# A change to a kernel

A Trainium2 kernel in Tile for eight cores. Each change is traced through the code before it is run; then its result is given, and at the end why.

## The inputs

From the reference program:

~~~python
D_MODEL = 1024
BATCH = 1
SEQ = 2048
DEPTH = 1
N_ATTN_HEADS = 4
ATTN_HEAD_DIM = 64
ATTN_V_DIM = 2 * ATTN_HEAD_DIM
ATTN_WIDTH = N_ATTN_HEADS * ATTN_V_DIM
LRU_WIDTH = D_MODEL - ATTN_WIDTH
LRU_BLOCKS = 8
LRU_BLOCK_DIM = LRU_WIDTH // LRU_BLOCKS
LRU_CONV_WIDTH = 4
LRU_CONV_LEFT = 2
LRU_C = 8.0
N_DIRECTIONS = 2
IN_WIDTH = 3 * ATTN_WIDTH + 2 * LRU_WIDTH
D_FF = 2816
FFN_CONV_WIDTH = 3
FFN_CONV_LEFT = (FFN_CONV_WIDTH - 1) // 2
Q_BLOCK = 128
NORM_EPS = 1e-6
kernel_name = "hymba_diffattn_rglru_convglu_encoder"
_drawn_inputs = setup_float32
def setup_float32(seed: int = 0) -> dict:
    key = jax.random.key(0)
    ks = jax.random.split(key, 24)
    f32 = jnp.float32
    def nrm(k, shape, scale):
        return jax.random.normal(k, shape, f32) * scale
    a0 = jax.random.uniform(ks[12], (DEPTH, N_DIRECTIONS, LRU_WIDTH), f32, 0.9, 0.999)
    s0 = a0 ** (1.0 / LRU_C)
    lru_lambda = jnp.log(s0) - jnp.log1p(-s0)
    return {
        "x": jax.random.normal(ks[0], (BATCH, SEQ, D_MODEL), f32),
        "attn_norm_g": 1.0 + nrm(ks[1], (DEPTH, D_MODEL), 0.02),
        "w_in": nrm(ks[2], (DEPTH, D_MODEL, IN_WIDTH), D_MODEL ** -0.5),
        "lambda_q1": nrm(ks[3], (DEPTH, ATTN_HEAD_DIM), 0.1),
        "lambda_k1": nrm(ks[4], (DEPTH, ATTN_HEAD_DIM), 0.1),
        "lambda_q2": nrm(ks[5], (DEPTH, ATTN_HEAD_DIM), 0.1),
        "lambda_k2": nrm(ks[6], (DEPTH, ATTN_HEAD_DIM), 0.1),
        "subln_g": 1.0 + nrm(ks[7], (DEPTH, ATTN_V_DIM), 0.02),
        "lru_conv_w": nrm(ks[8], (DEPTH, LRU_CONV_WIDTH, LRU_WIDTH), LRU_CONV_WIDTH ** -0.5),
        "lru_conv_b": nrm(ks[9], (DEPTH, LRU_WIDTH), 0.02),
        "lru_w_a": nrm(ks[10], (DEPTH, N_DIRECTIONS, LRU_BLOCKS, LRU_BLOCK_DIM, LRU_BLOCK_DIM), LRU_BLOCK_DIM ** -0.5),
        "lru_b_a": nrm(ks[11], (DEPTH, N_DIRECTIONS, LRU_WIDTH), 0.1),
        "lru_w_x": nrm(ks[13], (DEPTH, N_DIRECTIONS, LRU_BLOCKS, LRU_BLOCK_DIM, LRU_BLOCK_DIM), LRU_BLOCK_DIM ** -0.5),
        "lru_b_x": nrm(ks[14], (DEPTH, N_DIRECTIONS, LRU_WIDTH), 0.1),
        "lru_lambda": lru_lambda,
        "w_out": nrm(ks[15], (DEPTH, D_MODEL, D_MODEL), D_MODEL ** -0.5),
        "ffn_norm_g": 1.0 + nrm(ks[16], (DEPTH, D_MODEL), 0.02),
        "w_up": nrm(ks[17], (DEPTH, D_MODEL, 2 * D_FF), D_MODEL ** -0.5),
        "ffn_conv_w": nrm(ks[18], (DEPTH, FFN_CONV_WIDTH, 2 * D_FF), FFN_CONV_WIDTH ** -0.5),
        "ffn_conv_b": nrm(ks[19], (DEPTH, 2 * D_FF), 0.02),
        "w_down": nrm(ks[20], (DEPTH, D_FF, D_MODEL), D_FF ** -0.5),
        "final_norm_g": 1.0 + nrm(ks[21], (D_MODEL,), 0.02),
    }
def setup_float32(seed=0):
    import zlib
    import numpy as np
    out = dict(_drawn_inputs(seed))
    spreads = {}
    factors = {'lambda_q1': 3.932,
     'lambda_k1': 2.854,
     'lambda_q2': 8.0,
     'subln_g': 5.196,
     'lru_b_a': 5.804,
     'lru_b_x': 4.545,
     'ffn_norm_g': 4.282,
     'ffn_conv_b': 4.373,
     'final_norm_g': 2.746}
    for name, (base, spread) in spreads.items():
        noise = np.random.default_rng([zlib.crc32(name.encode()), seed]).standard_normal(out[name].shape)
        drawn = base * np.exp(spread * noise) if base else spread * noise
        out[name] = __import__('jax').numpy.asarray(drawn.astype(out[name].dtype))
    for name, factor in factors.items():
        out[name] = (out[name] * factor).astype(out[name].dtype)
    return out
def setup_inputs():
    return {k: jnp.asarray(v).astype(jnp.bfloat16) for k, v in setup_float32(0).items()}
~~~

## The kernel

This version passes the check below.

~~~python
import numpy as np
import ml_dtypes
import concourse.bass as bass
import concourse.tile as tile
from concourse import mybir
BF = mybir.dt.bfloat16
F32 = mybir.dt.float32
AF = mybir.ActivationFunctionType
ALU = mybir.AluOpType
AX = mybir.AxisListType
GROUPS = [list(range(8))]
EPS = 1e-6
D = 1024
S = 2048
DFF = 2816
KB = 1024
def input_shard_spec():
    ch = ("core_a", "core_b", "hbm")
    return {
        "lru_conv_w": (None, None, ch),
        "lru_conv_b": (None, ch),
        "lru_w_a": (None, None, ch, None, None),
        "lru_b_a": (None, None, ch),
        "lru_w_x": (None, None, ch, None, None),
        "lru_b_x": (None, None, ch),
        "lru_lambda": (None, None, ch),
    }
def _tables():
    bf = ml_dtypes.bfloat16
    t = np.arange(S)
    hi, lo = (t // 128) * 128.0, (t % 128) * 1.0
    one, zero = np.ones(S), np.zeros(S)
    aug = np.zeros((8, 3, 5, S), np.float32)
    corr = np.zeros((8, 128, 128), np.float32)
    sc = np.zeros((8, 4), np.float32)
    j = np.arange(128)[:, None]
    i = np.arange(128)[None, :]
    for r in range(8):
        c = 8.0 * 2.0 ** (-2 * (r // 2 + 1))
        aug[r, 0] = np.stack([-c * hi, -c * lo, one, one, zero])
        aug[r, 1] = -aug[r, 0]
        aug[r, 1, 2:4] = -1.0
        aug[r, 2] = np.stack([one, one, c * hi, c * lo, one])
        corr[r] = -2.0 * c * np.maximum(j - i, 0)
        sc[r] = [1.0 - r % 2, -(r % 2), 0.0 if r == 0 else 1.0, 0.0 if r == 7 else 1.0]
    return aug.astype(bf), corr.astype(bf), sc
def kernel(tc, ins, outs):
    nc = tc.nc
    with tc.tile_pool(name="sb", bufs=1) as sb, tc.tile_pool(
        name="ps", bufs=1, space=bass.MemoryType.PSUM
    ) as ps:
        ET = mybir.EngineType
        with tc.manual_schedule(engines={ET.PE, ET.Activation, ET.DVE, ET.Pool, ET.SP}):
            _body(tc, nc, ins, outs, sb, ps)
def _body(tc, nc, ins, outs, sb, ps):
    pe, act, dve, pool, sp = nc.tensor, nc.scalar, nc.vector, nc.gpsimd, nc.sync
    cnt = [0]
    def T(shape, dt, off, name):
        cnt[0] += 1
        n = f"{name}_{cnt[0]}"
        return sb.tile(shape, dt, offset=off, name=n, tag=n)
    def P(shape, bank, name, dt=F32):
        cnt[0] += 1
        n = f"{name}_{cnt[0]}"
        return ps.tile(shape, dt, offset=bank * 2048, name=n, tag=n)
    cur = [0]
    def C(shape, dt, name):
        size = int(np.prod(shape[1:])) * (2 if dt == BF else 4)
        size = (size + 31) // 32 * 32
        t = T(shape, dt, cur[0], name)
        cur[0] += size
        return t
    pid = nc.partition_id()
    aug_np, corr_np, sc_np = _tables()
    id_d = nc.inline_tensor(np.eye(128).astype(ml_dtypes.bfloat16), name="id_tab")
    aug_d = nc.inline_tensor(aug_np, name="aug_tab")
    sc_d = nc.inline_tensor(sc_np, name="sc_tab")
    ct_d = nc.inline_tensor(corr_np, name="corr_tab")
    halo_d = nc.dram_tensor("halo_rows", [8, 2, D], BF)
    ident_t = C([128, 128], BF, "ident")
    corr_t = C([128, 128], BF, "corr")
    ident, corr = ident_t[:], corr_t[:]
    ident2t = C([128, 64], BF, "ident2t")
    eps = C([128, 2], F32, "eps")
    sct = C([128, 4], F32, "sct")
    gatt = C([128, 8], BF, "gatt")
    gatt32 = C([128, 8], F32, "gatt32")
    gffn = C([128, 8], BF, "gffn")
    gffn32 = C([128, 8], F32, "gffn32")
    gsub = C([128, 1], BF, "gsub")
    gsub32 = C([128, 1], F32, "gsub32")
    gfin = C([128, D], BF, "gfin")
    cwr = C([44, 4, 128], BF, "cwr")
    cw32 = C([128, 4, 44], F32, "cw32")
    lpar = C([128, 8], BF, "lpar")
    lpar32 = C([128, 8], F32, "lpar32")
    kk = C([128, 6], F32, "kk")
    wga = C([64, 2, 64], BF, "wga")
    wgx = C([64, 2, 64], BF, "wgx")
    dg = C([64, 4, 128], BF, "dg")
    lq = C([128, 4, 64], BF, "lq")
    lp = C([128, 2, 64], F32, "lp")
    ls = C([128, 4], F32, "ls")
    fac = C([128, 1], F32, "fac")
    ssq = C([128, 4], F32, "ssq")
    mhalf = C([128, 4], F32, "mhalf")
    rs = C([128, 16], F32, "rs")
    rso = C([128, 8], F32, "rso")
    fss = C([128, 8], F32, "fss")
    hcol = C([128, 8, 2], BF, "hcol")
    O_WOUT = 9 * KB
    assert cur[0] <= O_WOUT, cur[0]
    O_WUP = O_WOUT + 16 * KB
    O_WDN = O_WUP + 88 * KB
    O_R = O_WDN + 44 * KB
    cur[0] = O_R
    rQ = C([69, 8, 512], BF, "rQ")
    QR = C([69, 8, 256], BF, "QR")
    V = C([128, 16, 129], BF, "V")
    O_PT = cur[0]
    cur[0] += 6 * KB
    oS = [C([128, 8, 128], BF, "oS") for _ in range(2)]
    cS = [C([128, 8, 128], BF, "cS") for _ in range(2)]
    yr = C([128, 4, 256], BF, "yr")
    O_YSD = cur[0]
    ysd = C([64, 8, 256], BF, "ysd")
    xm = C([128, 2, D], BF, "xm")
    O_X2 = cur[0]
    x2 = C([128, 2, D], F32, "x2")
    O_TMP = cur[0]
    rX = T([64, 8, 512], BF, O_X2, "rX")
    win = T([128, 8, 2560], BF, O_WUP, "win")
    o = O_WUP + 44 * KB
    hT = T([128, 8, 256], BF, o, "hT")
    xs = T([128, 2, D], BF, o + 4 * KB, "xs")
    junk = T([128, 2, D], BF, o + 8 * KB, "junk")
    sV = T([128, 8, 2, 129], BF, o + 12 * KB, "sV")
    o = O_WUP + 66 * KB
    sX = T([64, 8, 512], BF, o, "sX")
    sQ = T([64, 8, 512], BF, o + 8 * KB, "sQ")
    x = ins["x"]
    w_in = ins["w_in"]
    for d in range(2):
        hs = slice(64 * d, 64 * d + 64)
        act.dma_start(out=lpar[hs, 7:8], in_=ins["lru_lambda"][:, d, :].rearrange("o c -> c o"))
    sp.dma_start(out=ident, in_=id_d[:, :])
    for t in range(2):
        sp.dma_start(out=xm[:, t, :], in_=x[0, bass.ds(pid * 256 + t * 128, 128), :])
    sp.dma_start(out=gatt[:], in_=ins["attn_norm_g"][0, :].rearrange("(k p) -> p k", p=128))
    def load_win(c0, n):
        sp.dma_start(
            out=win[:, :, c0 : c0 + n], in_=w_in[0, :, c0 : c0 + n].rearrange("(k p) c -> p k c", p=128)
        )
    for c0 in (1536, 2048, 1792, 2304):
        load_win(c0, 256)
    for d in range(2):
        hs = slice(64 * d, 64 * d + 64)
        sp.dma_start(out=lpar[hs, 0:4], in_=ins["lru_conv_w"][0].rearrange("t c -> c t"))
        sp.dma_start(out=lpar[hs, 4:5], in_=ins["lru_conv_b"].rearrange("o c -> c o"))
        sp.dma_start(out=lpar[hs, 5:6], in_=ins["lru_b_a"][:, d, :].rearrange("o c -> c o"))
        sp.dma_start(out=lpar[hs, 6:7], in_=ins["lru_b_x"][:, d, :].rearrange("o c -> c o"))
    sp.dma_start(out=wga[:], in_=ins["lru_w_a"][0, :, 0].rearrange("d i j -> i d j"))
    sp.dma_start(out=wgx[:], in_=ins["lru_w_x"][0, :, 0].rearrange("d i j -> i d j"))
    for i, nm in enumerate(("lambda_q1", "lambda_k1", "lambda_q2", "lambda_k2")):
        sp.dma_start(out=lq[:, i, :], in_=ins[nm][:, :].to_broadcast([128, 64]))
    for c0 in (0, 512, 256, 768):
        load_win(c0, 256)
    load_win(1024, 256)
    load_win(1280, 256)
    pool.dma_start(out=corr, in_=ct_d[bass.ds(pid, 1), :, :].rearrange("o p f -> p (o f)"))
    pool.dma_start(out=sct[:], in_=sc_d[bass.ds(pid, 1), :].to_broadcast([128, 4]))
    warm = T([128, 512], BF, O_PT, "warm")
    dve.memset(warm[:], 0.0)
    dve.memset(eps[:, 0:1], EPS)
    dve.memset(mhalf[:], -0.5)
    dve.memset(sV[:, :, :, 128:129], 1.0)
    xr = T([64, S + 3], BF, O_WDN, "xr")
    dve.memset(xr[:, 0:2], 0.0)
    dve.memset(xr[:, S + 2 : S + 3], 0.0)
    pw = P([128, 512], 7, "pwarm")
    for i in range(14):
        pe.matmul(pw[:], warm[:, 0:128], warm[:], start=True, stop=True)
    dve.tensor_copy(kk[:, 0:1], lpar[:, 7:8])
    act.activation(kk[:, 1:2], kk[:, 0:1], AF.Abs)
    act.activation(kk[:, 1:2], kk[:, 1:2], AF.Exp, scale=-1.0)
    act.activation(kk[:, 1:2], kk[:, 1:2], AF.Ln, bias=1.0)
    def rstd(ap, n, width):
        pool.tensor_scalar(ap, ap, 1.0 / n, EPS, ALU.mult, ALU.add)
        pool.tensor_tensor(ap, ap, mhalf[:, 0:width], ALU.pow)
    act.activation(junk[:, 0, :], xm[:, 0, :], AF.Square, accum_out=ssq[:, 0:1])
    dve.tensor_tensor_reduce(
        junk[:, 1, :], xm[:, 1, :], xm[:, 1, :], 1.0, 0.0, ALU.mult, ALU.add, ssq[:, 1:2]
    )
    dve.tensor_copy(gatt32[:], gatt[:])
    rstd(ssq[:, 0:1], D, 1)
    rstd(ssq[:, 1:2], D, 1)
    for t_, i in ((rQ[64:69, :, 0:256], 0), (QR[64:69, :, :], 1), (rQ[64:69, :, 256:512], 2)):
        pool.dma_start(
            out=t_, in_=aug_d[bass.ds(pid, 1), i, :, :].rearrange("o r (R t) -> (o r) R t", R=8)
        )
    for t in range(2):
        dve.tensor_scalar(xs[:, t, :], xm[:, t, :], ssq[:, t : t + 1], None, ALU.mult)
    for t in range(2):
        tp = P([128, 8, 128], t, "tp", BF)
        for k in range(8):
            pe.transpose(tp[:, k, :], xs[:, t, k * 128 : (k + 1) * 128], ident)
        for k in range(8):
            dst, g = hT[:, k, t * 128 : (t + 1) * 128], gatt32[:, k : k + 1]
            if k % 2:
                act.activation(dst, tp[:, k, :], AF.Copy, scale=g)
            else:
                dve.tensor_scalar(dst, tp[:, k, :], g, None, ALU.mult)
    dve.tensor_scalar(kk[:, 2:3], kk[:, 0:1], -1.0, 0.0, ALU.mult, ALU.max)
    dve.tensor_tensor(kk[:, 3:4], kk[:, 1:2], kk[:, 2:3], ALU.add)
    dve.tensor_scalar(kk[:, 4:5], kk[:, 3:4], -4.0, None, ALU.mult)
    dve.tensor_scalar(kk[:, 5:6], kk[:, 3:4], 4.0, None, ALU.mult)
    kneg, kpos = kk[:, 4:5], kk[:, 5:6]
    nbk = [0]
    def proj(c0, name):
        nbk[0] += 1
        pg = P([128, 256], 4 + nbk[0] % 4, name)
        for k in range(8):
            pe.matmul(pg[:], win[:, k, c0 : c0 + 128], hT[:, k, :], start=k == 0, stop=k == 7)
        return pg
    def proj_qk(m):
        pg = proj(128 * m, "pq")
        for e in range(2):
            dve.tensor_copy(sQ[:, 2 * m + e, 0:256], pg[64 * e : 64 * e + 64, :])
        pg = proj(512 + 128 * m, "pk")
        for e in range(2):
            act.copy(sQ[:, 2 * m + e, 256:512], pg[64 * e : 64 * e + 64, :])
    def proj_v(t):
        nbk[0] += 1
        pv = P([128, 4, 128], 4 + nbk[0] % 4, "pv")
        for k in range(8):
            pe.matmul(
                pv[:], hT[:, k, t * 128 : (t + 1) * 128], win[:, k, 1024:1536], start=k == 0, stop=k == 7
            )
        for c in range(2):
            (act.copy if c else dve.tensor_copy)(sV[:, c::2, t, 0:128], pv[:])
    def alltoall(dst, src, pattern="R p S c -> S p R c", **kw):
        with tc.collective(replica_groups=GROUPS, shared_outs=[dst], sems=1) as cc:
            (recv,) = cc.sems
            cc.remote_dma_broadcast_einops(dst, src, remote_sem=recv, rearrange=pattern, **kw)
            cc.wait_inc(recv, 16, acquire=[dst])
    xcb = T([128, S], BF, O_WDN + 5 * KB, "xcb")
    th_r = T([128, S], F32, O_WDN + 9 * KB, "th_r")
    th_i = T([128, S], BF, O_WDN + 17 * KB, "th_i")
    aa = T([128, S], F32, O_WDN + 21 * KB, "aa")
    tau = T([128, S], BF, O_WDN + 29 * KB, "tau")
    uu = T([128, S], BF, O_WDN + 33 * KB, "uu")
    hh = T([128, S], BF, O_WDN + 9 * KB, "hh")
    def conv(c):
        px = P([128, 512], c % 2, "px")
        for t in range(4):
            pe.matmul(px[:], dg[:, t, :], xr[:, c * 512 + t : c * 512 + t + 512], start=t == 0, stop=t == 3)
        dve.tensor_scalar(xcb[:, c * 512 : c * 512 + 512], px[:], lpar32[:, 4:5], None, ALU.add)
    def gates(c):
        cs = slice(c * 512, (c + 1) * 512)
        for w, i, dst in ((wga, 5, th_r), (wgx, 6, th_i)):
            pr = P([128, 512], i - 3, "pr")
            pe.matmul(pr[:], w[:].rearrange("i d j -> i (d j)"), xcb[0:64, cs], start=True, stop=True)
            act.activation(dst[:, cs], pr[:], AF.Tanh, bias=lpar32[:, i : i + 1], scale=0.5)
        act.activation(aa[:, cs], th_r[:, cs], AF.Exp, bias=kneg, scale=kneg)
        act.activation(tau[:, cs], th_r[:, cs], AF.Tanh, bias=kpos, scale=kpos)
        dve.scalar_tensor_tensor(th_i[:, cs], th_i[:, cs], 1.0, xcb[:, cs], ALU.add, ALU.mult)
        dve.scalar_tensor_tensor(uu[:, cs], aa[:, cs], 0.25, aa[:, cs], ALU.mult, ALU.mult)
        dve.scalar_tensor_tensor(tau[:, cs], uu[:, cs], 0.25, tau[:, cs], ALU.add, ALU.mult)
    for m in range(4):
        pg = proj(1536 + 128 * m, "pxr")
        for e in range(2):
            dve.tensor_copy(sX[:, 2 * m + e, 0:256], pg[64 * e : 64 * e + 64, :])
        pg = proj(2048 + 128 * m, "pgr")
        for e in range(2):
            act.activation(sX[:, 2 * m + e, 256:512], pg[64 * e : 64 * e + 64, :], AF.Gelu_apprx_tanh)
        if m == 2:
            dve.tensor_copy(lpar32[:], lpar[:])
            dve.tensor_scalar(lpar32[:, 5:7], lpar32[:, 5:7], 0.5, None, ALU.mult)
            for h in range(2):
                hs = slice(64 * h, 64 * h + 64)
                dve.tensor_copy(ident2t[hs, :], ident[hs, hs])
                for t in range(4):
                    dve.tensor_scalar(
                        dg[:, t, hs], ident[0:64, 0:64], lpar32[0:64, t : t + 1], None, ALU.mult
                    )
    alltoall(rX[:], sX[:])
    proj_qk(0)
    proj_qk(1)
    dve.tensor_tensor(lp[:], lq[:, 0:4:2, :], lq[:, 1:4:2, :], ALU.mult)
    dve.tensor_reduce(ls[:, 0:2], lp[:], AX.X, ALU.add)
    dve.tensor_copy(xr[:, 2 : S + 2].rearrange("p (R t) -> p R t", R=8), rX[:, :, 0:256])
    proj_qk(2)
    conv(0)
    proj_qk(3)
    conv(1)
    alltoall(rQ[0:64], sQ[:])
    gates(0)
    proj_v(0)
    conv(2)
    gates(1)
    proj_v(1)
    Vr = V[:].rearrange("p (R t) v -> p R (t v)", R=8)
    alltoall(Vr, sV[:].rearrange("p S t v -> p S (t v)"))
    conv(3)
    act.activation(ls[:, 2:4], ls[:, 0:2], AF.Exp)
    dve.tensor_copy(QR[0:64, :, :], rQ[0:64, :, 0:256])
    gates(2)
    gates(3)
    dve.tensor_tensor(ls[:, 0:1], ls[:, 2:3], ls[:, 3:4], ALU.subtract)
    dve.tensor_scalar(ls[:, 1:2], ls[:, 0:1], 0.2, None, ALU.add)
    dve.scalar_tensor_tensor(fac[:], ls[:, 1:2], sct[:, 1:2], sct[:, 0:1], ALU.mult, ALU.add)
    wout = T([128, 8, D], BF, O_WOUT, "wout")
    w_out = ins["w_out"]
    for f in range(4):
        sp.dma_start(out=wout[:, f, :], in_=w_out[0, 128 * f : 128 * f + 128, :])
    for r in range(8):
        sp.dma_start(
            out=wout[16 * r : 16 * r + 16, 4:8, :],
            in_=w_out[0, 512 + 64 * r : 576 + 64 * r, :].rearrange("(f p) n -> p f n", p=16),
        )
    sp.dma_start(out=gffn[:], in_=ins["ffn_norm_g"][0, :].rearrange("(k p) -> p k", p=128))
    sp.dma_start(out=gsub[:], in_=ins["subln_g"].rearrange("o p -> p o"))
    for t in range(3):
        sp.dma_start(out=cwr[:, t, :], in_=ins["ffn_conv_w"][0, t, :].rearrange("(k p) -> k p", p=128))
    sp.dma_start(out=cwr[:, 3, :], in_=ins["ffn_conv_b"][0, :].rearrange("(k p) -> k p", p=128))
    sp.dma_start(out=gfin[:], in_=ins["final_norm_g"].rearrange("(o n) -> o n", o=1).to_broadcast([128, D]))
    wup = []
    for q in range(4):
        w = T([128, 2, 2 * DFF], BF, O_WUP + 22 * KB * q, "wup")
        for k in range(2):
            r0 = (2 * q + k) * 128
            for h in range(2):
                sp.dma_start(
                    out=w[:, k, h * DFF : (h + 1) * DFF],
                    in_=ins["w_up"][0, r0 : r0 + 128, h * DFF : (h + 1) * DFF],
                )
        wup.append(w)
    wdn = [T([128, 11, D], BF, O_WDN + 22 * KB * q, "wdn") for q in range(2)]
    def load_wdn(q):
        for f in range(11):
            r0 = (11 * q + f) * 128
            sp.dma_start(out=wdn[q][:, f, :], in_=ins["w_down"][0, r0 : r0 + 128, :])
    steps = [(par, hf, jp) for par in range(2) for hf in range(2) for jp in range(8)]
    pts, pos = {}, {}
    def scores(g):
        par, hf, jp = steps[g]
        blocks = [par + 2 * (4 * hf + b) for b in range(4)]
        ts = slice(par * 128, par * 128 + 128)
        qv = [rQ[:, 4 * hf : 4 * hf + 4, ts], QR[:, 4 * hf : 4 * hf + 4, ts]]
        s = P([128, 2, 512], 4 * (1 - g % 2), "s")
        for jj in range(2):
            j = 2 * jp + jj
            kt = rQ[:, jp, 256 + jj * 128 : 384 + jj * 128]
            nr = sum(1 for b in blocks if b < j)
            dia = j in blocks
            if nr:
                pe.matmul(
                    s[:, jj, 0 : nr * 128], kt, qv[1][:, 0:nr, :], start=True, stop=True, skip_group_check=True
                )
            if nr < 4:
                pe.matmul(
                    s[:, jj, nr * 128 : 512], kt, qv[0][:, nr:4, :], start=True, stop=not dia,
                    skip_group_check=True,
                )
            if dia:
                pe.matmul(
                    s[:, jj, nr * 128 : nr * 128 + 128], ident, corr, start=False, stop=True,
                    skip_group_check=True,
                )
        pt = T([128, 2, 512], BF, O_PT + 2 * KB * (g % 3), "pt")
        act.activation(pt[:], s[:], AF.Exp, scale=0.125)
        pts[g] = pt
    def pv(g):
        par, hf, jp = steps[g]
        if jp == 0:
            pos[g // 8] = [P([128, 2, 129], 6 + b, "po") for b in range(2)]
        po = pos[g // 8]
        for jj in range(2):
            j = 2 * jp + jj
            for b in range(4):
                pe.matmul(
                    po[b // 2][:, b % 2, :], pts[g][:, jj, b * 128 : (b + 1) * 128], V[:, j, :],
                    start=j == 0 and b % 2 == 0, stop=j == 15, skip_group_check=True,
                )
        if jp == 7:
            g0 = (g // 8) * 4
            for b in range(2):
                r2 = rs[:, g0 + 2 * b : g0 + 2 * b + 2]
                dve.reciprocal(r2, po[b][:, :, 128:129])
                dve.tensor_scalar(r2, r2, fac[:, 0:1], None, ALU.mult)
                for e in range(2):
                    c = 2 * b + e
                    dve.tensor_scalar(
                        oS[par][:, 4 * hf + c, :], po[b][:, e, 0:128], rs[:, g0 + c : g0 + c + 1], None, ALU.mult
                    )
    def attn(g0, g1, fill):
        for g in range(g0, g1):
            if g + 1 < 32:
                scores(g + 1)
            pv(g)
            for fn in fill.get(g, ()):
                fn()
    def lru_sqrt():
        for c in range(4):
            cs = slice(c * 512, (c + 1) * 512)
            act.activation(tau[:, cs], tau[:, cs], AF.Sqrt)
            dve.tensor_tensor(uu[:, cs], tau[:, cs], th_i[:, cs], ALU.mult)
        dve.tensor_tensor_scan(hh[0:64, :], aa[0:64, :], uu[0:64, :], 0.0, ALU.mult, ALU.add)
        dve.tensor_tensor_scan(
            hh[64:128, ::-1], aa[64:128, ::-1], uu[64:128, ::-1], 0.0, ALU.mult, ALU.add
        )
    def lru_out(c):
        py = P([64, 2, 256], 2 + c % 2, "py")
        pe.matmul(py[:], ident2t[:], hh[:, c * 512 : (c + 1) * 512], start=True, stop=True)
        dve.tensor_tensor(
            ysd[:, 2 * c : 2 * c + 2, :], py[:], rX[:, 2 * c : 2 * c + 2, 256:512], ALU.mult
        )
    def lru_send():
        alltoall(yr[:], ysd[:], "R (f p) S c -> S (R p) f c", sizes=dict(f=4))
    hf1 = T([128, 8, 128], BF, O_TMP, "hf1")
    hf2 = T([128, 8, 134], BF, O_YSD, "hf2")
    class Mix:
        def __init__(self, t):
            ob = O_WDN + 22 * KB + 7 * KB * t
            self.t = t
            self.od = T([128, 4, 128], BF, ob, "od")
            self.osq = T([128, 4, 128], BF, ob + KB, "osq")
            self.onT = T([128, 4, 128], BF, ob + 2 * KB, "onT")
            self.hs = T([128, D], BF, ob + 3 * KB, "hs")
            self.xq = T([128, D], BF, ob + 5 * KB, "xq")
        def a(self):
            t, od = self.t, self.od
            dve.tensor_tensor(od[:], cS[t][:, 0:8:2, :], cS[t][:, 1:8:2, :], ALU.add)
            self.ro = rso[:, 4 * t : 4 * t + 4]
            for h in range(4):
                if t == 0:
                    dve.tensor_tensor_reduce(
                        self.osq[:, h, :], od[:, h, :], od[:, h, :], 1.0, 0.0, ALU.mult, ALU.add,
                        self.ro[:, h : h + 1],
                    )
                else:
                    act.activation(self.osq[:, h, :], od[:, h, :], AF.Square, accum_out=self.ro[:, h : h + 1])
            rstd(self.ro, 128, 4)
        def b(self):
            od = self.od
            for h in range(4):
                dve.tensor_scalar(od[:, h, :], od[:, h, :], self.ro[:, h : h + 1], None, ALU.mult)
            tq = P([128, 4, 128], 2, "tq", BF)
            for h in range(4):
                pe.transpose(tq[:, h, :], od[:, h, :], ident)
            if self.t == 0:
                dve.tensor_scalar(self.onT[:], tq[:], gsub32[:, 0:1], None, ALU.mult)
            else:
                act.activation(self.onT[:], tq[:], AF.Copy, scale=gsub32[:, 0:1])
        def c(self, i):
            t = self.t
            if i == 0:
                self.px2 = P([128, 2, 512], 2, "px2")
            ts = slice(t * 128, (t + 1) * 128)
            h = i // 2
            for f in range(4 * (i % 2), 4 * (i % 2) + 4):
                lhs = yr[:, f, ts] if f < 4 else self.onT[:, f - 4, :]
                pe.matmul(
                    self.px2[:, h, :], lhs, wout[:, (f + 4) % 8, h * 512 : (h + 1) * 512], start=f == 0, stop=f == 7
                )
            if i % 2:
                hsl = slice(h * 512, (h + 1) * 512)
                dve.tensor_tensor(x2[:, t, hsl], self.px2[:, h, :], xm[:, t, hsl], ALU.add)
        def d(self):
            t = self.t
            self.ss = fss[:, t : t + 1]
            if t == 0:
                dve.tensor_tensor_reduce(
                    self.xq[:], x2[:, t, :], x2[:, t, :], 1.0, 0.0, ALU.mult, ALU.add, self.ss
                )
            else:
                act.activation(self.xq[:], x2[:, t, :], AF.Square, accum_out=self.ss)
            rstd(self.ss, D, 1)
        def e(self):
            t, hs = self.t, self.hs
            if t == 0:
                dve.tensor_scalar(hs[:], x2[:, t, :], self.ss, None, ALU.mult)
            else:
                act.activation(hs[:], x2[:, t, :], AF.Copy, scale=self.ss)
        def f(self):
            tp = P([128, 8, 128], 2, "tpn", BF)
            for k in range(8):
                pe.transpose(tp[:, k, :], self.hs[:, k * 128 : (k + 1) * 128], ident)
            for k in range(8):
                g = gffn32[:, k : k + 1]
                if self.t == 0:
                    dve.tensor_scalar(hf1[:, k, :], tp[:, k, :], g, None, ALU.mult)
                elif k % 2:
                    dve.tensor_scalar(hf2[:, k, 5:133], tp[:, k, :], g, None, ALU.mult)
                else:
                    act.activation(hf2[:, k, 5:133], tp[:, k, :], AF.Copy, scale=g)
    def ffn_params():
        pc = P([128, 4, 44], 3, "pc", BF)
        for i in range(4):
            pe.transpose(pc[:, i, :], cwr[:, i, :], ident[0:44, 0:44])
        dve.tensor_copy(cw32[:], pc[:])
        dve.tensor_copy(gffn32[:], gffn[:])
        dve.tensor_scalar(gsub32[:], gsub[:], 0.8, None, ALU.mult)
    scores(0)
    fill = {0: [lru_sqrt], 8: [lambda: lru_out(0), lambda: lru_out(1)], 9: [lambda: lru_out(2), lambda: lru_out(3)],
            10: [lru_send], 12: [ffn_params]}
    attn(0, 16, fill)
    alltoall(cS[0][:], oS[0][:])
    m0, m1 = Mix(0), Mix(1)
    attn(16, 32, {18: [m0.a], 20: [m0.b], 22: [lambda: m0.c(0)], 23: [lambda: m0.c(1)], 24: [lambda: m0.c(2)],
                  25: [lambda: m0.c(3)], 26: [m0.d], 28: [m0.e], 29: [m0.f]})
    alltoall(cS[1][:], oS[1][:])
    load_wdn(0)
    gt1 = T([128, 22, 128], BF, O_R, "gt1")
    gt2 = T([128, 22, 132], BF, O_R + 6 * KB, "gt2")
    nfb = [0]
    def up(hsrc, n, gt, g0, fill):
        m = n - 2
        prev = None
        def finish(f, ac, gl):
            act.activation(gl[:, 0:m], ac[:, 0, 0:m], AF.Gelu_apprx_tanh)
            pool.tensor_tensor(gt[:, f, g0 : g0 + m], gl[:, 0:m], ac[:, 1, 0:m], ALU.mult)
        for f in range(22):
            nfb[0] += 1
            i = nfb[0]
            pu = P([128, 2, n], (0, 1, 4, 5)[i % 4], "pu")
            ac = T([128, 2, 132], F32, O_PT + 1056 * (i % 4), "ac")
            gl = T([128, 132], BF, O_PT + 4224 + 288 * (i % 4), "gl")
            fis = (f, f + 22)
            for half, fi in enumerate(fis):
                for k in range(8):
                    pe.matmul(
                        pu[:, half, :], wup[k // 2][:, k % 2, fi * 128 : (fi + 1) * 128], hsrc[:, k, :],
                        start=k == 0, stop=k == 7,
                    )
            for half, fi in enumerate(fis):
                act.activation(
                    ac[:, half, 0:m], pu[:, half, 1 : m + 1], AF.Identity,
                    bias=cw32[:, 3, fi : fi + 1], scale=cw32[:, 1, fi : fi + 1],
                )
            for tap in (0, 2):
                for half, fi in enumerate(fis):
                    dve.scalar_tensor_tensor(
                        ac[:, half, 0:m], pu[:, half, tap : tap + m], cw32[:, tap, fi : fi + 1], ac[:, half, 0:m],
                        ALU.mult, ALU.add,
                    )
            if prev:
                finish(*prev)
            prev = (f, ac, gl)
            for fn in fill.get(f, ()):
                fn()
        finish(*prev)
    def halo():
        with tc.collective(replica_groups=GROUPS, shared_outs=[halo_d[:, :, :]], sems=2) as cc:
            for i, src in enumerate((m0.hs[0:1, :], m1.hs[127:128, :])):
                cc.remote_dma_broadcast_einops(
                    halo_d[:, i, :], src, remote_sem=cc.sems[i], repeat="R p c -> S (R p) c"
                )
                cc.wait_inc(cc.sems[i], 16, acquire=[halo_d[:, i, :]])
        with nc.allow_non_contiguous_dma(reason="halo"):
            for i, off in ((0, 7), (1, 1)):
                sp.dma_start(
                    out=hcol[:, :, i],
                    in_=halo_d[bass.ds((pid + off) % 8, 1), 1 - i, :].rearrange("o (k p) -> p (o k)", p=128),
                )
        load_wdn(1)
    def halo_in():
        for i, col in ((0, 0), (1, 133)):
            dve.scalar_tensor_tensor(
                hf2[:, :, col], hcol[:, :, i], sct[:, 2 + i : 3 + i], gffn32[:], ALU.mult, ALU.mult
            )
        dve.tensor_copy(hf2[:, :, 1:3], hf1[:, :, 0:2])
        dve.tensor_copy(hf2[:, :, 3:5], hf1[:, :, 126:128])
    up(hf1, 128, gt1, 1, {1: [m1.a], 3: [m1.b], 5: [lambda: m1.c(0)], 6: [lambda: m1.c(1)], 7: [lambda: m1.c(2)],
                          8: [lambda: m1.c(3)], 10: [m1.d], 12: [m1.e, halo], 14: [m1.f], 20: [halo_in]})
    up(hf2, 134, gt2, 0, {})
    pool.tensor_copy(gt1[:, :, 0:128:127], gt2[:, :, 0:4:3])
    for t in (1, 0):
        gsrc = gt2[:, :, 4:132] if t else gt1
        pd = P([128, 2, 512], 6 if t else 2, "pd")
        xo = T([128, D], F32, O_WUP + 4 * KB * t, "xo")
        jk = T([128, D], BF, O_WUP + 8 * KB + 2 * KB * t, "jk")
        fin = T([128, D], BF, O_WUP + 12 * KB + 2 * KB * t, "fin")
        ev = T([128, 8, D], BF, O_WUP + 20 * KB + 16 * KB * t, "ev")
        fs = fss[:, 2 + 3 * t : 5 + 3 * t]
        for h in range(2):
            hsl = slice(h * 512, (h + 1) * 512)
            for f in range(22):
                pe.matmul(
                    pd[:, h, :], gsrc[:, f, :], wdn[f // 11][:, f % 11, hsl], start=f == 0, stop=f == 21
                )
            dve.tensor_tensor(xo[:, hsl], pd[:, h, :], x2[:, t, hsl], ALU.add)
            act.activation(jk[:, hsl], xo[:, hsl], AF.Square, accum_out=fs[:, h : h + 1])
        dve.tensor_tensor(fs[:, 2:3], fs[:, 0:1], fs[:, 1:2], ALU.add)
        rstd(fs[:, 2:3], D, 1)
        dve.scalar_tensor_tensor(fin[:], xo[:], fs[:, 2:3], gfin[:], ALU.mult, ALU.mult)
        with tc.collective(replica_groups=GROUPS, shared_outs=[ev[:]], sems=1) as cc:
            (recv,) = cc.sems
            cc.remote_dma_broadcast_einops(ev[:], fin[:], remote_sem=recv, repeat="R p f -> S p R f")
            cc.wait_inc(recv, 16, acquire=[ev[:]])
        nc.sync.dma_start(
            out=outs[0][0].rearrange("(r t p) n -> t p r n", r=8, t=2)[t], in_=ev[:]
        )
~~~

## The check

Each version is built for the chip and then run in the instruction-level simulator with its race detector on. The run must end, and the outputs must be finite and agree with the reference within bounds. A version can fail by a data race, a semaphore race, a deadlock, NaN or inf, wrong values, a read of memory that it has not written, or a refusal by the build. The simulator fills memory that was never written with NaN and refuses most reads of bytes that still belong to an earlier tile. Tile gives a tile its slot at its first write; tiles of one tag take their slots in the order in which the code first writes them, while other ready work may be reordered; a deadlock over slots is found when the kernel is built.

## Change 1, to the kernel above

~~~diff
--- before.py
+++ after.py
@@ -95,9 +95,9 @@
     lpar = C([128, 8], BF, "lpar")
     lpar32 = C([128, 8], F32, "lpar32")
     kk = C([128, 6], F32, "kk")
-    wga = C([64, 2, 64], BF, "wga")
-    wgx = C([64, 2, 64], BF, "wgx")
-    dg = C([64, 4, 128], BF, "dg")
+    wga = C([128, 2, 64], BF, "wga")
+    wgx = C([128, 2, 64], BF, "wgx")
+    dg = C([128, 4, 128], BF, "dg")
     lq = C([128, 4, 64], BF, "lq")
     lp = C([128, 2, 64], F32, "lp")
     ls = C([128, 4], F32, "ls")
@@ -114,8 +114,8 @@
     O_WDN = O_WUP + 88 * KB
     O_R = O_WDN + 44 * KB
     cur[0] = O_R
-    rQ = C([69, 8, 512], BF, "rQ")
-    QR = C([69, 8, 256], BF, "QR")
+    rQ = C([128, 8, 512], BF, "rQ")
+    QR = C([128, 8, 256], BF, "QR")
     V = C([128, 16, 129], BF, "V")
     O_PT = cur[0]
     cur[0] += 6 * KB
@@ -153,16 +153,6 @@
         )
     for c0 in (1536, 2048, 1792, 2304):
         load_win(c0, 256)
-    for d in range(2):
-        hs = slice(64 * d, 64 * d + 64)
-        sp.dma_start(out=lpar[hs, 0:4], in_=ins["lru_conv_w"][0].rearrange("t c -> c t"))
-        sp.dma_start(out=lpar[hs, 4:5], in_=ins["lru_conv_b"].rearrange("o c -> c o"))
-        sp.dma_start(out=lpar[hs, 5:6], in_=ins["lru_b_a"][:, d, :].rearrange("o c -> c o"))
-        sp.dma_start(out=lpar[hs, 6:7], in_=ins["lru_b_x"][:, d, :].rearrange("o c -> c o"))
-    sp.dma_start(out=wga[:], in_=ins["lru_w_a"][0, :, 0].rearrange("d i j -> i d j"))
-    sp.dma_start(out=wgx[:], in_=ins["lru_w_x"][0, :, 0].rearrange("d i j -> i d j"))
-    for i, nm in enumerate(("lambda_q1", "lambda_k1", "lambda_q2", "lambda_k2")):
-        sp.dma_start(out=lq[:, i, :], in_=ins[nm][:, :].to_broadcast([128, 64]))
     for c0 in (0, 512, 256, 768):
         load_win(c0, 256)
     load_win(1024, 256)
@@ -174,12 +164,14 @@
     dve.memset(eps[:, 0:1], EPS)
     dve.memset(mhalf[:], -0.5)
     dve.memset(sV[:, :, :, 128:129], 1.0)
-    xr = T([64, S + 3], BF, O_WDN, "xr")
-    dve.memset(xr[:, 0:2], 0.0)
-    dve.memset(xr[:, S + 2 : S + 3], 0.0)
+    xr = T([128, S + 3], BF, O_WDN, "xr")
+    for t_ in (wga, wgx, dg):
+        dve.memset(t_[64:128], 0.0)
     pw = P([128, 512], 7, "pwarm")
-    for i in range(14):
-        pe.matmul(pw[:], warm[:, 0:128], warm[:], start=True, stop=True)
+    def warmup(n):
+        for _ in range(n):
+            pe.matmul(pw[:], warm[:, 0:128], warm[:], start=True, stop=True)
+    warmup(16)
     dve.tensor_copy(kk[:, 0:1], lpar[:, 7:8])
     act.activation(kk[:, 1:2], kk[:, 0:1], AF.Abs)
     act.activation(kk[:, 1:2], kk[:, 1:2], AF.Exp, scale=-1.0)
@@ -194,10 +186,25 @@
     dve.tensor_copy(gatt32[:], gatt[:])
     rstd(ssq[:, 0:1], D, 1)
     rstd(ssq[:, 1:2], D, 1)
+    pool.memset(rQ[64:128], 0.0)
+    pool.memset(QR[64:128], 0.0)
     for t_, i in ((rQ[64:69, :, 0:256], 0), (QR[64:69, :, :], 1), (rQ[64:69, :, 256:512], 2)):
         pool.dma_start(
             out=t_, in_=aug_d[bass.ds(pid, 1), i, :, :].rearrange("o r (R t) -> (o r) R t", R=8)
         )
+    for d in range(2):
+        hs = slice(64 * d, 64 * d + 64)
+        pool.dma_start(out=lpar[hs, 0:4], in_=ins["lru_conv_w"][0].rearrange("t c -> c t"))
+        pool.dma_start(out=lpar[hs, 4:5], in_=ins["lru_conv_b"].rearrange("o c -> c o"))
+        pool.dma_start(out=lpar[hs, 5:6], in_=ins["lru_b_a"][:, d, :].rearrange("o c -> c o"))
+        pool.dma_start(out=lpar[hs, 6:7], in_=ins["lru_b_x"][:, d, :].rearrange("o c -> c o"))
+    pool.dma_start(out=wga[0:64], in_=ins["lru_w_a"][0, :, 0].rearrange("d i j -> i d j"))
+    pool.dma_start(out=wgx[0:64], in_=ins["lru_w_x"][0, :, 0].rearrange("d i j -> i d j"))
+    for i, nm in enumerate(("lambda_q1", "lambda_k1", "lambda_q2", "lambda_k2")):
+        pool.dma_start(out=lq[:, i, :], in_=ins[nm][:, :].to_broadcast([128, 64]))
+    pool.memset(xr[64:128, :], 0.0)
+    pool.memset(xr[0:64, 0:2], 0.0)
+    pool.memset(xr[0:64, S + 2 : S + 3], 0.0)
     for t in range(2):
         dve.tensor_scalar(xs[:, t, :], xm[:, t, :], ssq[:, t : t + 1], None, ALU.mult)
     for t in range(2):
@@ -210,6 +217,7 @@
                 act.activation(dst, tp[:, k, :], AF.Copy, scale=g)
             else:
                 dve.tensor_scalar(dst, tp[:, k, :], g, None, ALU.mult)
+    warmup(6)
     dve.tensor_scalar(kk[:, 2:3], kk[:, 0:1], -1.0, 0.0, ALU.mult, ALU.max)
     dve.tensor_tensor(kk[:, 3:4], kk[:, 1:2], kk[:, 2:3], ALU.add)
     dve.tensor_scalar(kk[:, 4:5], kk[:, 3:4], -4.0, None, ALU.mult)
@@ -259,7 +267,7 @@
         cs = slice(c * 512, (c + 1) * 512)
         for w, i, dst in ((wga, 5, th_r), (wgx, 6, th_i)):
             pr = P([128, 512], i - 3, "pr")
-            pe.matmul(pr[:], w[:].rearrange("i d j -> i (d j)"), xcb[0:64, cs], start=True, stop=True)
+            pe.matmul(pr[:], w[:].rearrange("i d j -> i (d j)"), xcb[:, cs], start=True, stop=True)
             act.activation(dst[:, cs], pr[:], AF.Tanh, bias=lpar32[:, i : i + 1], scale=0.5)
         act.activation(aa[:, cs], th_r[:, cs], AF.Exp, bias=kneg, scale=kneg)
         act.activation(tau[:, cs], th_r[:, cs], AF.Tanh, bias=kpos, scale=kpos)
@@ -281,14 +289,14 @@
                 dve.tensor_copy(ident2t[hs, :], ident[hs, hs])
                 for t in range(4):
                     dve.tensor_scalar(
-                        dg[:, t, hs], ident[0:64, 0:64], lpar32[0:64, t : t + 1], None, ALU.mult
+                        dg[0:64, t, hs], ident[0:64, 0:64], lpar32[0:64, t : t + 1], None, ALU.mult
                     )
     alltoall(rX[:], sX[:])
     proj_qk(0)
     proj_qk(1)
     dve.tensor_tensor(lp[:], lq[:, 0:4:2, :], lq[:, 1:4:2, :], ALU.mult)
     dve.tensor_reduce(ls[:, 0:2], lp[:], AX.X, ALU.add)
-    dve.tensor_copy(xr[:, 2 : S + 2].rearrange("p (R t) -> p R t", R=8), rX[:, :, 0:256])
+    dve.tensor_copy(xr[0:64, 2 : S + 2].rearrange("p (R t) -> p R t", R=8), rX[:, :, 0:256])
     proj_qk(2)
     conv(0)
     proj_qk(3)
@@ -309,8 +317,15 @@
     dve.tensor_tensor(ls[:, 0:1], ls[:, 2:3], ls[:, 3:4], ALU.subtract)
     dve.tensor_scalar(ls[:, 1:2], ls[:, 0:1], 0.2, None, ALU.add)
     dve.scalar_tensor_tensor(fac[:], ls[:, 1:2], sct[:, 1:2], sct[:, 0:1], ALU.mult, ALU.add)
+    sp.dma_start(out=gffn[:], in_=ins["ffn_norm_g"][0, :].rearrange("(k p) -> p k", p=128))
+    sp.dma_start(out=gsub[:], in_=ins["subln_g"].rearrange("o p -> p o"))
+    for t in range(3):
+        sp.dma_start(out=cwr[:, t, :], in_=ins["ffn_conv_w"][0, t, :].rearrange("(k p) -> k p", p=128))
+    sp.dma_start(out=cwr[:, 3, :], in_=ins["ffn_conv_b"][0, :].rearrange("(k p) -> k p", p=128))
+    sp.dma_start(out=gfin[:], in_=ins["final_norm_g"].rearrange("(o n) -> o n", o=1).to_broadcast([128, D]))
     wout = T([128, 8, D], BF, O_WOUT, "wout")
     w_out = ins["w_out"]
+    pool.tensor_copy(wout[0:1, 0, 0:1], V[0:1, 0, 0:1])
     for f in range(4):
         sp.dma_start(out=wout[:, f, :], in_=w_out[0, 128 * f : 128 * f + 128, :])
     for r in range(8):
@@ -318,28 +333,17 @@
             out=wout[16 * r : 16 * r + 16, 4:8, :],
             in_=w_out[0, 512 + 64 * r : 576 + 64 * r, :].rearrange("(f p) n -> p f n", p=16),
         )
-    sp.dma_start(out=gffn[:], in_=ins["ffn_norm_g"][0, :].rearrange("(k p) -> p k", p=128))
-    sp.dma_start(out=gsub[:], in_=ins["subln_g"].rearrange("o p -> p o"))
-    for t in range(3):
-        sp.dma_start(out=cwr[:, t, :], in_=ins["ffn_conv_w"][0, t, :].rearrange("(k p) -> k p", p=128))
-    sp.dma_start(out=cwr[:, 3, :], in_=ins["ffn_conv_b"][0, :].rearrange("(k p) -> k p", p=128))
-    sp.dma_start(out=gfin[:], in_=ins["final_norm_g"].rearrange("(o n) -> o n", o=1).to_broadcast([128, D]))
-    wup = []
-    for q in range(4):
-        w = T([128, 2, 2 * DFF], BF, O_WUP + 22 * KB * q, "wup")
-        for k in range(2):
-            r0 = (2 * q + k) * 128
-            for h in range(2):
-                sp.dma_start(
-                    out=w[:, k, h * DFF : (h + 1) * DFF],
-                    in_=ins["w_up"][0, r0 : r0 + 128, h * DFF : (h + 1) * DFF],
-                )
-        wup.append(w)
-    wdn = [T([128, 11, D], BF, O_WDN + 22 * KB * q, "wdn") for q in range(2)]
-    def load_wdn(q):
-        for f in range(11):
-            r0 = (11 * q + f) * 128
-            sp.dma_start(out=wdn[q][:, f, :], in_=ins["w_down"][0, r0 : r0 + 128, :])
+    wup = [T([128, 2, 2 * DFF], BF, O_WUP + 22 * KB * q, "wup") for q in range(4)]
+    wdn = [T([128, D], BF, O_WDN + 2 * KB * f, "wdn") for f in range(22)]
+    def load_wup(i, after):
+        k, h = i // 2, i % 2
+        dst = wup[k // 2][:, k % 2, h * DFF : (h + 1) * DFF]
+        pool.tensor_copy(dst[0:1, 0:1], after)
+        sp.dma_start(out=dst, in_=ins["w_up"][0, k * 128 : k * 128 + 128, h * DFF : (h + 1) * DFF])
+    def load_wdn(f, after):
+        dst = wdn[f][:]
+        pool.tensor_copy(dst[0:1, 0:1], after)
+        sp.dma_start(out=dst, in_=ins["w_down"][0, f * 128 : f * 128 + 128, :])
     steps = [(par, hf, jp) for par in range(2) for hf in range(2) for jp in range(8)]
     pts, pos = {}, {}
     def scores(g):
@@ -375,13 +379,15 @@
         if jp == 0:
             pos[g // 8] = [P([128, 2, 129], 6 + b, "po") for b in range(2)]
         po = pos[g // 8]
-        for jj in range(2):
-            j = 2 * jp + jj
-            for b in range(4):
-                pe.matmul(
-                    po[b // 2][:, b % 2, :], pts[g][:, jj, b * 128 : (b + 1) * 128], V[:, j, :],
-                    start=j == 0 and b % 2 == 0, stop=j == 15, skip_group_check=True,
-                )
+        for b2 in range(2):
+            for jj in range(2):
+                j = 2 * jp + jj
+                for e in range(2):
+                    b = 2 * b2 + e
+                    pe.matmul(
+                        po[b2][:, e, :], pts[g][:, jj, b * 128 : (b + 1) * 128], V[:, j, :],
+                        start=j == 0 and e == 0, stop=j == 15, skip_group_check=True,
+                    )
         if jp == 7:
             g0 = (g // 8) * 4
             for b in range(2):
@@ -397,6 +403,8 @@
         for g in range(g0, g1):
             if g + 1 < 32:
                 scores(g + 1)
+            if g % 2 == 0:
+                load_wup(g // 2, pts[g][0:1, 0, 0:1])
             pv(g)
             for fn in fill.get(g, ()):
                 fn()
@@ -510,7 +518,6 @@
     attn(16, 32, {18: [m0.a], 20: [m0.b], 22: [lambda: m0.c(0)], 23: [lambda: m0.c(1)], 24: [lambda: m0.c(2)],
                   25: [lambda: m0.c(3)], 26: [m0.d], 28: [m0.e], 29: [m0.f]})
     alltoall(cS[1][:], oS[1][:])
-    load_wdn(0)
     gt1 = T([128, 22, 128], BF, O_R, "gt1")
     gt2 = T([128, 22, 132], BF, O_R + 6 * KB, "gt2")
     nfb = [0]
@@ -524,8 +531,8 @@
             nfb[0] += 1
             i = nfb[0]
             pu = P([128, 2, n], (0, 1, 4, 5)[i % 4], "pu")
-            ac = T([128, 2, 132], F32, O_PT + 1056 * (i % 4), "ac")
-            gl = T([128, 132], BF, O_PT + 4224 + 288 * (i % 4), "gl")
+            ac = T([128, 2, 132], F32, O_R + 12 * KB + 1056 * (i % 6), "ac")
+            gl = T([128, 132], BF, O_R + 12 * KB + 6336 + 288 * (i % 6), "gl")
             fis = (f, f + 22)
             for half, fi in enumerate(fis):
                 for k in range(8):
@@ -563,7 +570,6 @@
                     out=hcol[:, :, i],
                     in_=halo_d[bass.ds((pid + off) % 8, 1), 1 - i, :].rearrange("o (k p) -> p (o k)", p=128),
                 )
-        load_wdn(1)
     def halo_in():
         for i, col in ((0, 0), (1, 133)):
             dve.scalar_tensor_tensor(
@@ -571,8 +577,14 @@
             )
         dve.tensor_copy(hf2[:, :, 1:3], hf1[:, :, 0:2])
         dve.tensor_copy(hf2[:, :, 3:5], hf1[:, :, 126:128])
-    up(hf1, 128, gt1, 1, {1: [m1.a], 3: [m1.b], 5: [lambda: m1.c(0)], 6: [lambda: m1.c(1)], 7: [lambda: m1.c(2)],
-                          8: [lambda: m1.c(3)], 10: [m1.d], 12: [m1.e, halo], 14: [m1.f], 20: [halo_in]})
+    def wd(f0, f1):
+        def run():
+            for f in range(f0, f1):
+                load_wdn(f, hf2[0:1, 0, 133:134] if f >= 11 else cS[1][0:1, 0, 0:1])
+        return run
+    up(hf1, 128, gt1, 1, {3: [m1.a], 5: [m1.b, wd(0, 3)], 7: [lambda: m1.c(0), wd(3, 6)], 8: [lambda: m1.c(1)],
+                          9: [lambda: m1.c(2)], 10: [lambda: m1.c(3)], 11: [m1.d, wd(6, 11)], 13: [m1.e, halo], 14: [m1.f],
+                          20: [halo_in, wd(11, 22)]})
     up(hf2, 134, gt2, 0, {})
     pool.tensor_copy(gt1[:, :, 0:128:127], gt2[:, :, 0:4:3])
     for t in (1, 0):
@@ -587,7 +599,7 @@
             hsl = slice(h * 512, (h + 1) * 512)
             for f in range(22):
                 pe.matmul(
-                    pd[:, h, :], gsrc[:, f, :], wdn[f // 11][:, f % 11, hsl], start=f == 0, stop=f == 21
+                    pd[:, h, :], gsrc[:, f, :], wdn[f][:, hsl], start=f == 0, stop=f == 21
                 )
             dve.tensor_tensor(xo[:, hsl], pd[:, h, :], x2[:, t, hsl], ALU.add)
             act.activation(jk[:, hsl], xo[:, hsl], AF.Square, accum_out=fs[:, h : h + 1])
~~~

### Trace

1. The diff, hunk by hunk.
 - `wga`, `wgx`, `dg`, `rQ`, `QR` grow to 128 partitions with unchanged bytes per partition.
 - Small parameter loads move from the SP queue to Pool, later in the text.
 - `xr` becomes [128, S+3]. The upper halves of `wga/wgx/dg` are zeroed on DVE, and those of `rQ/QR/xr` on Pool. `warmup(16)` and `warmup(6)` write bank 7.
 - The gates matmul uses all of `xcb`, `dg` writes go to rows 0:64, and the `xr` copy goes to rows 0:64.
 - The `gffn/gsub/cwr/gfin` loads move before `wout`, and a Pool copy from `V` lands in `wout`.
 - `load_wup(i, after)` and `load_wdn(f, after)` write one element on Pool, then DMA over it. `wdn` becomes 22 tiles.
 - `pv` is reordered by bank, and `attn` calls `load_wup` on even g.
 - `ac/gl` move to O_R+12 KB with six buffers. The fill points of `up` shift, and the down projection indexes `wdn[f]`.

2. Are partitions 69..127 of the score operands defined? `pool.memset(rQ[64:128], 0.0)` and the same for `QR` cover rows 64..127 over all columns. The three DMAs then write rows 64:69, with overlapping bytes, so Tile orders them behind the memsets. Rows 0:64 of `rQ` come from `alltoall(rQ[0:64], sQ[:])`, and those of `QR` from the DVE copy. Rows 69..127 contribute 0·0, so the scores keep their values. The remote writes touch rows 0:64 only, disjoint from the memset.

3. Are the convolution operands defined? `xr[64:128, :]`, `xr[0:64, 0:2]` and `xr[0:64, S+2:S+3]` are zeroed, and the DVE copy fills 2..S+1. The last conv read is c=3, t=3: columns 1539..2050, with width 2051, so it is inside. `dg[64:128]` is zeroed, and `dg[0:64, t, hs]` is written for both halves and four taps. The product over 128 rows equals the product over 64.

4. Does the gates matmul pick up a wrong half? `xcb` rows 64..127 hold the second copy of the convolution, which is finite because `dg` fills both column halves. `wga[64:128]` and `wgx[64:128]` are zero, so these rows add 0. Rows 0:64 of the weights are written by `pool.dma_start(out=wga[0:64], ...)`, earlier than `gates(0)`.

5. Moved loads: do readers come after them? `lpar` columns 0:7 are read at `lpar32[:]` in the m == 2 trip, after the moved text. Column 7 is still loaded by the ACT queue before `kk`. `lq` is read at `lp`, also later. The transposing loads have at most 64·4 = 256 short runs; they are plain, without cast or transpose flag, and the Trainium skill's DMA page allows irregular DMAs from GpSimd. `gffn`, `cwr` and `gsub` are read in `ffn_params`, at step 12 of the attention.

6. Does `warmup(6)` collide in bank 7? The transposes use banks 0 and 1. `proj` uses banks 5, 6, 7, 4 in turn, with bank 7 first at its third call, after `warmup(6)` on the same PE queue. Nothing reads `pw`. `warm` lies at O_PT, whose next tile is `pt` of g = 0, written by ACT much later.

7. Does `load_wup` cover every weight, and who orders its accesses? Even g from 0 to 30 give i = 0..15: g=0 is k=0, h=0; g=16 is i=8, k=4, h=0 in `wup[2]`; g=30 is i=15, k=7, h=1 in `wup[3]`. All sixteen halves are loaded. The source `pts[g]` exists because `scores(0)` precedes `attn` and `scores(g+1)` runs before step g+1. `dst[0:1, 0:1]` and the source are both [1,1] in SBUF, legal for Pool. The DMA overwrites the same element, so the write pair is a tracked dependency. Could a wait close a cycle? Pool waits for the Exp of step g. The later Exp into that slot, at g+3, waits for the Pool read and for `pv(g)`; both stand earlier in the text, so no edge points back.

8. Old tenants of the `wup` space: `win` occupies 0..40 KB; `hT`, `xs`, `junk` and `sV` lie within 44..61 KB; `sX` and `sQ` within 66..82 KB. Their last readers are the transposes (for `xs`), the projections and the three exchanges, all before `scores(0)`; `junk` is never read. The first Pool write into each new tile takes the release waits, and the DMA follows that write. The `wout` copy reads `V` after its `acquire`, and `wout` has its own 16 KB.

9. `pv` start flags: for each b2, j=0, e=0 starts the group in bank 6+b2 and clears the bank's bits. Then e=1 at j=0 finds them clear and overwrites. The Trainium skill's PSUM page describes exactly this, with start only on the first matmul in the bank and disjoint columns. The middle trip jp=4 only adds. At jp=7 both banks finish before the DVE reads. Each pair of groups stays in its own bank, so the reorder changes nothing numerically.

10. `wdn` tiles: tile f lies at O_WDN+2 KB·f. Tiles 0..10 cover 0..22 KB, over `xr`, `xcb`, `hh/th_r`, `th_i` and 1 KB of `aa`; the LRU finished with these by step 10 of the attention. Tiles 11..21 cover 22..44 KB, over the Mix buffers at 22..36 KB. They are written by `wd(11, 22)` at f=20, after `m1.f` at 14 and `halo` at 13, the last readers of the two `hs` tiles. Do 0, 3, 6 and 11 split fully? (0,3), (3,6), (6,11), (11,22) make all 22. Source `hf2[0:1,0,133:134]` is written by `halo_in`, which precedes `wd` in the list. Source `cS[1]` was acquired after `attn`, and nothing overlays it: see the next step.

11. `ac/gl` in bytes from O_R: `rQ` 8192 plus `QR` 4096 put `V` at 12288, with 4128 bytes, so O_PT is 16416 and ends at 22560. Six `ac` take 12288..18624, and six `gl` take 18624..20352, each 264 within 288. `gt2` ends at 6144+5808 = 11952, below 12288. So the new tiles overlay `V` and `pt`, and the long finished `warm` under `pt`; the last readers of `V` and `pt` are `pv(31)` and the Pool copy at g=30. `finish` lags one trip, inside the six-deep rotation. The trip f=0 uses i=1, and f=6 returns to that slot after its multiply was issued at f=1.

12. The shifted fills keep the order a, b, c(0..3), d, e, f for `m1`; `halo` still follows `m1.e`, and `halo_in` follows both `halo` and `m1.f`. `m1` uses banks 2 and 3, `pu` uses 0, 1, 4, 5. The down projection reads `wdn[f][:, hsl]` with shape [128,512], as the matmul needs.

13. Weighing: no place leaves an undefined, unordered or oversized access. The riskiest new accesses are the one-element Pool writes into tiles that replace old tenants, and they are closed by `sp.dma_start(out=dst, ...)` on the same bytes behind them, with all old readers earlier in the text. The zero rows are closed by the memsets. The forecast is that the version passes, with some residue for the moved Pool DMAs and for the overlay of `V`.

Verdict before the run: it passes the check (chance of passing: 87 in 100).

### Result

The version passed the check.

## Why change 1 passed

A near version deadlocked:

~~~text
concourse.bass_interp.DeadlockException: Deadlock detected!
Tile wdn_98_613 (needed by I-1911, InstTensorCopy from kernel.py::345) is waiting for a slot of tag 'wdn_98' (without tag= or offset=, a tile's tag is its name) of pool 'sb' (bufs=1); live tiles on the bytes of that tag's free slots: hs_152_932.
Tile ac_275_2069 (needed by I-2087, InstActivation from kernel.py::544) is waiting for a slot of tag 'ac_275' (without tag= or offset=, a tile's tag is its name) of pool 'sb' (bufs=1); live tiles on the bytes of that tag's free slots: ac_257_1881.
[cut]
~~~

From that version to this one:

~~~diff
--- before.py
+++ after.py
@@ -335,5 +335,5 @@
         )
     wup = [T([128, 2, 2 * DFF], BF, O_WUP + 22 * KB * q, "wup") for q in range(4)]
-    wdn = [T([128, 11, D], BF, O_WDN + 22 * KB * q, "wdn") for q in range(2)]
+    wdn = [T([128, D], BF, O_WDN + 2 * KB * f, "wdn") for f in range(22)]
     def load_wup(i, after):
         k, h = i // 2, i % 2
@@ -342,5 +342,5 @@
         sp.dma_start(out=dst, in_=ins["w_up"][0, k * 128 : k * 128 + 128, h * DFF : (h + 1) * DFF])
     def load_wdn(f, after):
-        dst = wdn[f // 11][:, f % 11, :]
+        dst = wdn[f][:]
         pool.tensor_copy(dst[0:1, 0:1], after)
         sp.dma_start(out=dst, in_=ins["w_down"][0, f * 128 : f * 128 + 128, :])
@@ -581,5 +581,5 @@
         def run():
             for f in range(f0, f1):
-                load_wdn(f, m1.hs[0:1, 0:1] if f >= 11 else cS[1][0:1, 0, 0:1])
+                load_wdn(f, hf2[0:1, 0, 133:134] if f >= 11 else cS[1][0:1, 0, 0:1])
         return run
     up(hf1, 128, gt1, 1, {3: [m1.a], 5: [m1.b, wd(0, 3)], 7: [lambda: m1.c(0), wd(3, 6)], 8: [lambda: m1.c(1)],
@@ -600,5 +600,5 @@
             for f in range(22):
                 pe.matmul(
-                    pd[:, h, :], gsrc[:, f, :], wdn[f // 11][:, f % 11, hsl], start=f == 0, stop=f == 21
+                    pd[:, h, :], gsrc[:, f, :], wdn[f][:, hsl], start=f == 0, stop=f == 21
                 )
             dve.tensor_tensor(xo[:, hsl], pd[:, h, :], x2[:, t, hsl], ALU.add)
~~~

The delicate place is `load_wdn`: the first one-element Pool write into a `wdn` tile takes over the bytes of any older tiles there, so its wait stands in Pool's instruction order. Here `wdn` is 22 tiles of 2 KB. `wd(0, 3)`, `wd(3, 6)` and `wd(6, 11)` touch only the first 22 KB, where the LRU buffers ended long before. The Mix buffers take 22 to 36 KB from `O_WDN`, so only tiles 11 to 17 meet them. Tiles 11 to 21 are first written in `wd(11, 22)`, listed at f=20 after `m1.f` at 14, with source `hf2[0:1, 0, 133:134]` from `halo_in`.

The near version had two 22 KB tiles and, for f >= 11, the source `m1.hs[0:1, 0:1]`. The second tile covers all of `m1.hs`, so its first write, the `InstTensorCopy`, needs a slot whose live tile is `hs_152_932`, while that same instruction reads `m1.hs`. A tile still to be read by an instruction cannot be released before it. The number in a name is the count of `T` and `P` calls: counted through the near version, `wdn_98` is the second `wdn` tile, `hs_147` is `m0.hs` and `hs_152` is `m1.hs`. The `ac_275` line fits a follow-on: `finish` multiplies on Pool behind the stuck copy, so `ac_257` stays live. The rule comes from the message: a first write waits for live tiles on its bytes. That deadlock is found at build, so no program reached a chip.

The trace in hindsight. The forecast was right. Step 10 decided it: tiles 11 to 21 wait until after `m1.f`, and their source `hf2` lies outside the bytes being taken. It named the order but not the self-wait that a source inside the target would cause. Recounted, step 11 holds: `V` takes 16·129·2 = 4128 bytes, 12288 to 16416, and `pt` 16416 to 22560. Step 12 holds too: `px2` is 4 KB from bank 2, so banks 2 and 3. The pass settles the doubts left in step 13 about moved Pool DMAs and the overlay of `V`, in the simulator only.

To carry over. When a one-element write is added to delay a load into reused SBUF, check that its source tile does not lie on the bytes whose slot the write must first obtain, and that every old tenant's last reader comes earlier.
